# A change to a kernel

A Trainium2 kernel in raw Bass. Each change is traced through the code before it is run; then its result is given, and at the end why.

## The inputs

From the reference program:

~~~python
D_MODEL = 2048
BATCH = 1
SEQ = 512
DEPTH = 1
DEC_BATCH = 1
DEC_SEQ = 64
PAST_LEN = 512
CHUNK = 64
HEAD_DIM = 128
D_A = D_MODEL // 2
N_BLOCKS_A = D_A // HEAD_DIM
H_B = D_MODEL // 4 // HEAD_DIM
H_C = D_MODEL // 4 // HEAD_DIM
D_B = H_B * HEAD_DIM
D_C = H_C * HEAD_DIM
D_MIX = D_A + D_B + D_C
CONV_W = 4
LRU_C = 8.0
N_PREV_CHUNKS = 8
BAND = N_PREV_CHUNKS * CHUNK
REL_CLIP = 256
N_REL = 2 * REL_CLIP + 1
D_FF = 4 * D_MODEL
D_IN = 2 * D_A + 3 * D_B + 3 * D_C + H_C
SPLITS = (D_A, 2 * D_A, 2 * D_A + D_B, 2 * D_A + 2 * D_B, 2 * D_A + 3 * D_B,
          2 * D_A + 3 * D_B + D_C, 2 * D_A + 3 * D_B + 2 * D_C, 2 * D_A + 3 * D_B + 3 * D_C)
ALPHA = (2 * DEPTH) ** 0.25
BETA = (8 * DEPTH) ** -0.25
Q_BLOCK = 128
SCALE = HEAD_DIM ** -0.5
LN_EPS = 1e-5
NEG = -1e30
kernel_name = "hybrid_streaming_encoder_step"
~~~

The reference program's inputs, by name, type and shape:

~~~text
x_prompt: float32 [1, 512, 2048]
x_sample: float32 [1, 64, 2048]
state_conv: float32 [1, 1, 3, 1024]
state_lru: float32 [1, 1, 1024]
cache_band_k: float32 [1, 1, 512, 4, 128]
cache_band_v: float32 [1, 1, 512, 4, 128]
cache_fox_k: float32 [1, 1, 512, 4, 128]
cache_fox_v: float32 [1, 1, 512, 4, 128]
cache_fox_logf: float32 [1, 1, 512, 4]
w_in: float32 [1, 2048, 5124]
w_conv: float32 [1, 4, 1024]
b_conv: float32 [1, 1024]
w_rg_a: float32 [1, 8, 128, 128]
b_rg_a: float32 [1, 1024]
w_rg_x: float32 [1, 8, 128, 128]
b_rg_x: float32 [1, 1024]
lru_lambda: float32 [1, 1024]
rel_bias: float32 [1, 4, 513]
b_forget: float32 [1, 4]
g_mix: float32 [1, 2048]
w_out: float32 [1, 2048, 2048]
ln1_g: float32 [1, 2048]
ln1_b: float32 [1, 2048]
w_up: float32 [1, 2048, 8192]
w_down: float32 [1, 8192, 2048]
ln2_g: float32 [1, 2048]
ln2_b: float32 [1, 2048]
~~~

## The kernel

This version passes the check below. Parts that the changes do not touch are left out, as marked.

~~~python
import concourse.bass as bass
from concourse import mybir
from contextlib import ExitStack
F32, F32R = mybir.dt.float32, mybir.dt.float32r
ALU, ACT, AX = mybir.AluOpType, mybir.ActivationFunctionType, mybir.AxisListType
D, SEQ, DEC, PAST, HD, DA, DFF = 2048, 512, 64, 512, 128, 1024, 8192
TOK, HALF = SEQ + DEC, (SEQ + DEC) // 2
KT = D // 128
NA = DA // 128
NH = 4
CONV = 4
NREL, CLIP = 513, 256
# ... lines 13 to 17 left out
UK, UC = 8, 256
N_IB, N_I = 10, 20
IN_A = ((0, 0), (0, 1), (1, 0), (1, 1)) + tuple((j, g) for g in range(2, 8) for j in range(2)) + ((0, 8), (0, 9), (1, 8), (1, 9))
I_SNAP, I_C00, I_SIG, I_POST, I_COMBO, I_F = N_IB, N_IB, 3 * N_IB, 5 * N_IB, 4, 5
# ... lines 22 to 28 left out
N_SUPER, N_BLOCK = 3, 4
U_SUPER = 7 * N_BLOCK
N_O2, N_1A, N_1B, N_S = 2 * G_O2, 2 * G_1A, 2 * G_1B, 2 * G_S
N_F = N_S + N_SUPER * U_SUPER
N_E = N_F + 5 + 4 * N_BLOCK
# ... lines 34 to 39 left out
LOADS_F = LOADS_S + 3 * N_SUPER
POSTS_F = 6 * (N_ALL - N_BLOCK) + 6
C_O1 = 0
C_O2 = C_O1 + 8
SHIFT = (8, -8)
P_BANK = (6, 7, 4, 5, 6)
# ... lines 46 to 53 stand in the diff
CW = 580
S_AT = SEQ + CONV - 1
S_LEN = [128, 256, 384, SEQ, PAST + DEC]
S_OFF = [0, 128, 384, 768, 1280]
S_ALL = sum(S_LEN)
BW = 640
REV = BW - 1 - CLIP
# ... lines 61 to 68 stand in the diff
            return ctx.enter_context(nc.sbuf_tensor(name, shape, dt))
        def sem(name):
            return ctx.enter_context(nc.semaphore(name))
        class Region:
            def __init__(self):
                self.stack = ExitStack()
            def sb(self, name, shape, dt=F32):
                return self.stack.enter_context(nc.sbuf_tensor(name, shape, dt))
# ... lines 77 to 81 left out
        ident = sb("ident", [128, 128])
        ones = sb("ones", [128, 128])
# ... lines 84 to 87 left out
        last = sb("last", [128, 64])
        sb("behind_last", [64, 128])
        eps = sb("eps", [128, 1])
# ... lines 91 to 95 left out
        RST = sb("row_rstd", [128, 6])
# ... lines 97 to 102 left out
        M = r.sb("band_bias", [128, NH, BW])
        r.close()
        r = Region()
        BF = r.sb("fox_bias", [128, S_ALL])
# ... lines 107 to 112 left out
        CQ = [r.sb(f"c_tile{q}", [128, 2, HALF]) for q in range(2)]
# ... lines 114 to 116 left out
        ST = r.sb("row_stats", [128, 6, 8, 6])
# ... lines 118 to 120 left out
        A10_0, A11_0, A10_1F, SIG2F = (r.sb(n, [128, UK, UC]) for n in ("a10_even", "a11_even", "a10_odd_last", "sigma_last"))
        r.close()
        r = Region()
        E4 = r.sb("x1_e4", [128, KT, TOK], F32R)
# ... lines 125 to 131 stand in the diff
        r.close()
        R = sb("resid", [128, KT, TOK])
        r = Region()
        YH = r.sb("y_hi", [128, KT, TOK], F32R)
# ... lines 136 to 144 left out
        HE6, HB01, HE1 = (r.sb(f"h_{n}", [128, UK, HALF]) for n in ("e6", "b01", "e1"))
        r.close()
        r = Region()
        GR, BR, GQ = r.sb("ln2_g_rows", [128, D]), r.sb("ln2_b_rows", [128, D]), r.sb("ln2_g_quarters", [128, QC4])
# ... lines 149 to 151 left out
        S = r.sb("scores", [128, S_ALL])
# ... lines 153 to 167 left out
        YL = r.sb("y_lo", [128, KT, TOK], F32R)
# ... lines 169 to 172 left out
        r.close()
        r = Region()
        r.sb("x1_e7_hi_too", [128, UK * HALF])
# ... lines 176 to 182 stand in the diff
        r.close()
        r = Region()
        r.sb("h_e7_hi", [128, UK, HALF])
# ... lines 186 to 189 left out
        RAWX = [r.sb(f"raw_extra{s}", [128, UK, UC]) for s in range(2)]
# ... lines 191 to 231 left out
        Y1 = r.sb("y_1", [128, KT, HALF])
        r.close()
        sb("region_h", [128, KT * TOK])
        SSA = sb("ss_a", [128, TOK])
        FRAW = sb("w_forget", [128, KT, NH])
        LZ = sb("lz", [128, 4, NA])
        SUM8 = sb("sum_parts", [2 * NH + 1, NH])
# ... lines 239 to 245 stand in the diff
        A00, S10, S11 = RAW[0], [A10_0, A10_1], [A11_0, RAW[1]]
        HE4, HB10_E = R[:, UK:KT, 0:HALF], R[:, UK:KT, HALF:TOK]
        X1 = dict(b00=R[:, 0:UK, 0:HALF], b01=R[:, 0:UK, HALF:TOK], b10=R[:, UK:KT, 0:HALF], b11=R[:, UK:KT, HALF:TOK])
        HSD = nc.dram_tensor("h_scratch", [N_SB, 128, UK, HALF], F32).ap()
        VS = nc.dram_tensor("v_scratch", [N_ALL, 128, 2, HALF], F32).ap()
        YD = nc.dram_tensor("down_scratch", [2, 128, KT, HALF], F32).ap()
# ... lines 252 to 259 left out
        unit_done = sem("unit_done")
# ... lines 261 to 264 left out
        wf_in, wf_zero, wf_hi, wf_lo = sem("w_forget_in"), sem("w_forget_tail"), sem("w_forget_hi"), sem("w_forget_lo")
# ... lines 266 to 275 left out
        a_done, ti_done, th_done, gi_done = sem("a_done"), sem("ti_done"), sem("th_done"), sem("gi_done")
        xc_done, gp_done, gg_done = sem("first_tap_done"), sem("gelu_poly_done"), sem("gelu_gg_done")
        m2_done, sq_done = sem("m2_done"), sem("sq_done")
        y_done, ss_done = sem("y_done"), sem("ss_done")
# ... lines 280 to 285 left out
        ysq, yss, y_mm, y_sd, y_g = (sem(n) for n in ("ysq", "yss", "y_mm", "y_sd", "y_g"))
# ... lines 287 to 291 left out
        ln_sum, ln_mean, ln_xc, ln_sq, ln_ss, ln_var, ln_sd, ln_rs, ln_scaled, x1_done = (
            sem(f"ln1_{n}") for n in ("sum", "mean", "centred", "squared", "sumsq", "variance", "sd", "rstd", "scaled", "done"))
        xs_out, combo = sem("x1_out"), sem("x1_combination")
        f_hi, f_lo = sem("x1_hi"), sem("x1_lo")
# ... lines 296 to 303 left out
        y0_in = [sem(f"down_rest_in{b}") for b in range(4)]
        part_in = [sem(f"part_in{p}") for p in range(4)]
        vd_out, cd_out = ([sem(f"down_{n}{q}") for q in range(2)] for n in ("v_out", "c_out"))
        d_m0, d_ev = sem("down_first_tile"), [sem(f"down_added{m}") for m in range(2)]
        gb_in, rows_t, rows_c = sem("gain_shift_in"), sem("rows_t"), sem("rows_c")
        stats_done, row_sd, row_rs = sem("stats_done"), sem("row_sd"), sem("row_rstd")
        row_g, row_y, rs_diag = (sem(n) for n in ("row_gain", "row_y", "rstd_diagonal"))
# ... lines 311 to 319 stand in the diff
                self.eng, self.s, self.n, self.base, self.stack = eng, s, 0, 0, []
            def __call__(self, ins):
                ins.then_inc(self.s, 1)
                self.n += 1
                self.eng.wait_ge(self.s, self.base + self.n)
            def enter(self, i, per, times):
                self.stack.append((self.n, self.base, per, times))
# ... lines 327 to 455 left out
        def block_f(b):
            return N_SB + N_BLOCK * N_SUPER + b, N_F + 5 + 4 * b, POSTS_F + 5 * b
        def raw_e(v):
            return RAW[v % 2], raw_in[v % 2], 16 * (LOADS_F + 2 + v // 2 + 1)
        def tile_e(v):
            return 4 * P_E[v][1] + 2 * P_E[v][0]
# ... lines 462 to 468 stand in the diff
            return vd_out[b % 2], 16 * (5 * su + 3 + b // 2)
        def c_free(i, su, b):
            return cd_out[i], 16 * (7 * su + 3 + b)
        block = ctx.enter_context(nc.Block())
        @block.sync
        def _(sp):
# ... lines 475 to 496 left out
            sp.wait_ge(combo, 4)
            sp.wait_ge(f_lo, 4)
# ... lines 499 to 784 left out
            sp.dma_start(HB10_F[:, :, :], h_factor(1, 0, su)).then_inc(part_in[3], 16)
            sp.wait_ge(unit_done, n + 2 + 3)
            sp.wait_ge(lo_done, N_E + 3)
            weights_e(2)
            load_y0(1)
            for v in range(3, 7):
                sp.wait_ge(lo_done, N_E + v - 2 + 3)
# ... lines 792 to 810 stand in the diff
        def _(act):
            chain = Chain(act, act_c)
            load_piece(act, 0, 0)
            def hi_in(u, src):
                act.wait_ge(unit_done, u + 1)
                act.activation(WH[u % 2][:, :, :], src[:, :, :], ACT.Copy).then_inc(hi_done, 1)
# ... lines 817 to 819 left out
            def factor_hi_in(F, src, n):
                act.wait_ge(combo, n)
                act.activation(F[0][:, :, :], src, ACT.Copy).then_inc(f_hi, 1)
            def snapshot_in(a):
# ... lines 824 to 829 left out
                act.activation(VV[q][:, :, :], PS[:, b:b + 2, 0:HALF], ACT.Copy).then_inc(snap, 1)
                act.wait_ge(snap, g + 1)
                act.dma_start(VIN[g], VV[q][:, :, :]).then_inc(va_out[q], 16)
            def store_c00(g):
                act.wait_ge(c00_add, g + 1)
                act.dma_start(in_rows(0, g, 0), CQ[g % 2][:, :, :]).then_inc(ca_out[g % 2], 16)
# ... lines 836 to 845 left out
            for a in range(4, N_I):
# ... lines 847 to 856 left out
                if a == 5:
                    act.wait_ge(vec_t, 1)
                    act.activation(VT1[:, :], PS[:, 6, 0:96], ACT.Copy).then_inc(vec_done, 1)
# ... lines 860 to 1068 left out
            def deviation_c(h):
                act.wait_ge(y_mm, 2 + h)
                act.activation(QR[:, HALF * h:HALF * h + HALF], PS[:, 6 + h, 0:HALF], ACT.Sqrt, bias=eps[:, :],
                               scale=1.0 / (NH * HD)).then_inc(y_sd, 1)
# ... lines 1073 to 1087 left out
            def squares(p, h):
# ... lines 1089 to 1100 left out
            def hi_1a(a):
                buf, landed, count = raw_1a(a)
# ... lines 1103 to 1194 left out
            def hi_a(su, a):
                buf, landed, count = raw_a(su, a)
# ... lines 1197 to 1244 left out
            def first_products(su):
                A = phase_a(su)
                g, _ = sb_down(su, 0)
                for a in range(8):
# ... lines 1249 to 1261 left out
                    act.activation(tile[:, :, :], PS[:, b:b + 2, 0:HALF], ACT.Copy).then_inc(snap, 1)
                    for n, (F, raw) in enumerate(((F7, HE7[:, :, :]), (F6, HE6[:, :, :]), (F5, HE1[:, :, :]), (F4, HE4))):
                        if a == n:
                            act.wait_ge(combo, I_COMBO + 4 * su + 5 + n)
# ... lines 1266 to 1273 left out
            for a in range(5):
# ... lines 1275 to 1283 left out
                act.activation(tile[:, :, :], PS[:, b:b + 2, 0:HALF], ACT.Copy).then_inc(snap, 1)
                if a < 3:
                    act.wait_ge(combo, I_COMBO + 4 * su + 5 + a)
                    factor_hi((F7, F6, F5)[a], (HE7, HE6, HE1)[a][:, :, :])
            def hi_e(v):
                buf, landed, count = raw_e(v)
                act.wait_ge(landed, count)
                act.wait_ge(unit_done, N_E + v + 1)
                act.activation(WH[(v + 1) % 2][:, :, :], buf[:, :, :], ACT.Copy).then_inc(hi_done, 1)
            for b in range(N_BLOCK):
# ... lines 1294 to 1300 left out
                else:
                    hi_e(0)
                    hi_e(1)
                    act.wait_ge(combo, I_COMBO + 4 * su + 8)
                    factor_hi(F4F, HE1[:, :, :])
            def rows_copy(s):
# ... lines 1307 to 1316 stand in the diff
            def row_centred(h, t, n):
                act.wait_ge(row_rs, n)
                r = row_tile(h, t)
# ... lines 1320 to 1350 stand in the diff
            for s, n in ((lo_done, 2), (hi_done, 1), (unit_done, 2), (ev[0], 1), (ev[1], 1), (pv_done, 2), (yv, 1), (bf_done, 1),
                         (va_out[0], 16), (va_out[1], 16), (ca_out[0], 16), (ca_out[1], 16), (c_out[0], 16), (c_out[1], 16),
                         (v_out[1], 16), (d_ev[0], 1), (d_ev[1], 1), (raw_in[0], 32), (raw_in[1], 32)):
                dve.sem_inc(s, n)
            chain(dve.memset(eps[:, :], EPS))
            def lo_in(u, src):
                dve.wait_ge(hi_done, u + 2)
                dve.tensor_tensor(WL[u % 2][:, :, :], src[:, :, :], WH[u % 2][:, :, :].bitcast(F32), ALU.subtract).then_inc(lo_done, 1)
            def first_quarter_in(a):
# ... lines 1360 to 1364 left out
                dve.tensor_tensor(CQ[q][:, :, :], PS[:, b:b + 2, 0:HALF], VV[q][:, :, :], ALU.add).then_inc(c00_add, 1)
            def factor_lo_in(F, src, n):
                dve.wait_ge(f_hi, n)
                dve.tensor_tensor(F[1][:, :, :], src, F[0][:, :, :].bitcast(F32), ALU.subtract).then_inc(f_lo, 1)
            def combine_in(out, a, b, n, minus=False):
                if minus:
                    dve.scalar_tensor_tensor(out, a, -1.0, b, ALU.mult, ALU.subtract).then_inc(combo, 1)
                else:
                    dve.tensor_tensor(out, a, b, ALU.subtract).then_inc(combo, 1)
                dve.wait_ge(combo, n)
# ... lines 1375 to 1579 left out
            def head(hc):
                q, h, par = hc // NH, hc % NH, hc % 2
                def score(i):
                    n = DEC if i == 4 else 128
                    dve.wait_ge(sc, hc * 5 + (i + 1))
                    if q:
                        dve.wait_ge(bf_done, 5 * h + i + 2)
                        bias = BF[0:n, S_OFF[i]:S_OFF[i] + S_LEN[i]]
                    else:
                        at = 0 if i == 4 else 512 - 128 * i
                        bias = one(M, h)[0:n, at:at + S_LEN[i]]
# ... lines 1591 to 1676 left out
            def add_out(v, m):
                h, u = divmod(v, 8)
                dve.wait_ge(*((unit_done, N_O2 + v + 3) if m else (o_m0, v + 1)))
                at = R[:, 2 * u + m, HALF * h:HALF * h + HALF]
# ... lines 1681 to 1683 left out
            def wide(ap):
                return ap.unsqueeze(1).to_broadcast([128, 4, HALF])
# ... lines 1686 to 1843 left out
            def factor_rest(F, raw, n):
                dve.wait_ge(f_hi, I_F + n)
                dve.tensor_tensor(F[1][:, :, :], raw[:, :, :], F[0][:, :, :].bitcast(F32), ALU.subtract).then_inc(f_lo, 1)
# ... lines 1847 to 1987 left out
            def lo_e(v):
                buf, _, _ = raw_e(v)
                dve.wait_ge(hi_done, N_E + v + 2)
                dve.tensor_tensor(WL[(v + 1) % 2][:, :, :], buf[:, :, :], WH[(v + 1) % 2][:, :, :].bitcast(F32), ALU.subtract).then_inc(lo_done, 1)
            for b in range(N_BLOCK):
# ... lines 1993 to 2006 left out
                dve.tensor_tensor(CQ[0][:, :, :], PS[:, 2:4, 0:HALF], VV[q][:, :, :], ALU.add).then_inc(post, 1)
# ... lines 2008 to 2016 left out
                dve.scalar_tensor_tensor(CQ[1][:, :, :], PS[:, 4:6, 0:HALF], -1.0, CQ[0][:, :, :], ALU.mult, ALU.subtract).then_inc(post, 1)
                dve.scalar_tensor_tensor(VV[q][:, :, :], PS[:, 4:6, 0:HALF], -1.0, VV[q][:, :, :], ALU.mult, ALU.subtract).then_inc(post, 1)
# ... lines 2019 to 2021 left out
                else:
                    dve.wait_ge(part_in[0], 16 * (su + 3))
                    dve.wait_ge(post, I_POST + p + 3)
                    dve.tensor_tensor(Y1[:, 14:16, :], Y1[:, 14:16, :], CQ[1][:, :, :], ALU.add).then_inc(y1_added, 1)
                    lo_e(0)
                dve.wait_ge(unit_done, n + 3 + 3)
                dve.tensor_tensor(CQ[0][:, :, :], PS[:, 6:8, 0:HALF], CQ[0][:, :, :], ALU.add).then_inc(post, 1)
                if not final:
                    lo_1b(n + 5, 0, S10F[q])
                else:
                    dve.wait_ge(post, I_POST + p + 5)
                    dve.tensor_tensor(Y1[:, 12:14, :], Y1[:, 12:14, :], CQ[0][:, :, :], ALU.add).then_inc(y1_added, 1)
# ... lines 2034 to 2040 stand in the diff
                for t in range(2):
                    st = dve.bn_stats(out=ST[:, 3 * h + t, u, :], in_=row_tile(h, t)[:, UC * u:UC * u + UC])
# ... lines 2043 to 2049 stand in the diff
                chain(mv)
                chain(dve.bn_aggr(out=MV[0:32, 3 * h + 2, :], in_=ST[0:32, 3 * h + 2, :, :]))
                for q in range(1, 4):
                    dve.tensor_copy(MV[32 * q:32 * q + 32, 3 * h + 2, :], MV[0:32, 3 * h + 2, :])
                for t in range(2):
                    mv = dve.bn_aggr(out=MV[:, 3 * h + t, :], in_=ST[:, 3 * h + t, :, :])
                mv.then_inc(stats_done, 1)
                dve.wait_ge(stats_done, STATS + n)
            def gain(h, t, c):
                r = row_tile(h, t)[:, c]
                dve.scalar_tensor_tensor(r, r, MV[:, 3 * h + t, 0:1], (GQ if t == 2 else GR)[:, c], ALU.subtract, ALU.mult).then_inc(row_g, 1)
            def shift(n, h, t, c):
                r = row_tile(h, t)[:, c]
                dve.wait_ge(row_g, n)
                dve.scalar_tensor_tensor(r, r, RST[:, 3 * h + t:3 * h + t + 1], (BQ if t == 2 else BR)[:, c], ALU.mult, ALU.add).then_inc(row_y, 1)
            def row_rstd(n, h):
                dve.wait_ge(row_sd, ROW_SD + n)
                dve.reciprocal(RST[:, 3 * h:3 * h + 3], RST[:, 3 * h:3 * h + 3]).then_inc(row_rs, 1)
# ... lines 2068 to 2118 stand in the diff
            chain(pool.memset(ident[:, :], 0.0))
            pool.affine_select(out=ident[:, :], in_=ident[:, :], compare_op=ALU.not_equal, fill=1.0, base=0,
                               pattern=[[-1, 128]], channel_multiplier=1).then_inc(const_done, 1)
            pool.memset(ones[:, :], 1.0).then_inc(const_done, 1)
            pool.memset(FW[:, 2 * NH * KT:].bitcast(F32), 0.0).then_inc(wf_zero, 1)
# ... lines 2124 to 2136 left out
            for dst, at, src in rows:
                v = src.rearrange("a (t p) -> (a t) p", p=128)
                pool.dma_start(dst[at:at + v.shape[0], :], v).then_inc(vec_in, 16)
            pool.dma_start(LF[:, 4:8, :], fox_logf.rearrange("(j p) h -> p j h", p=128)).then_inc(vec_in, 16)
            pool.dma_start(SUM8[2 * NH:2 * NH + 1, :], b_forget).then_inc(vec_in, 16)
# ... lines 2142 to 2159 left out
            def gelu_arg(i):
                pool.wait_ge(gp_done, i + 1)
                settle(pool)
                pool.tensor_tensor(AA[:, 0:TOK], AA[:, 0:TOK], GT[:, :], ALU.mult).then_inc(gi_done, 1)
# ... lines 2164 to 2195 left out
            for h in range(NH):
                pool.wait_ge(fb_in, 16 * (h + 1))
                for i in range(5):
                    n = DEC if i == 4 else 128
                    src = flat(FB)[0:n, SEQ:SEQ + PAST + DEC] if i == 4 else flat(FB)[:, 0:S_LEN[i]]
                    at = BF[0:n, S_OFF[i]:S_OFF[i] + S_LEN[i]]
# ... lines 2202 to 2207 left out
            for k in range(KT):
                pool.wait_ge(o_ev[k % 2], k // 2 + 1)
                if k == 0:
                    pool.tensor_copy(NS[:, :], R[:, 0, 0:HALF]).then_inc(ln_sum, 1)
                else:
                    pool.tensor_tensor(NS[:, :], NS[:, :], R[:, k, 0:HALF], ALU.add).then_inc(ln_sum, 1)
                pool.wait_ge(ln_sum, k + 1)
            pool.wait_ge(snap, I_SNAP + 4)
            for h in range(2):
                c = slice(HALF * h, HALF * h + HALF)
                for p in range(4):
                    pool.wait_ge(x1_done, KT * h + 4 * p + 4)
# ... lines 2220 to 2227 left out
            for su in range(N_SUPER):
# ... lines 2229 to 2240 left out
                for b in range(N_BLOCK):
                    g, _ = sb_down(su, b)
                    for count, i, l, tile, out in ((9, 1, 1, CQ[1], cd_out[1]), (11, 0, 1, CQ[0], cd_out[0]), (12, 1, 0, VV[b % 2], vd_out[b % 2])):
                        pool.wait_ge(post, I_POST + 6 * g + count)
                        add_rows(b, i, l, tile, out)
            for a, (j, b) in enumerate(P_F):
                pool.wait_ge(snap, I_SNAP + 2 * N_SB + 8 * N_SUPER + a + 1)
# ... lines 2248 to 2250 left out
                else:
                    pool.wait_ge(*((cd_out[0], 16 * (7 * N_SUPER + 2)) if b else (vd_out[0], 16 * (5 * N_SUPER + 2))))
                add_rows(b, 0, 0, tile, out)
            for b in range(N_BLOCK):
                _, _, p = block_f(b)
                for count, i, l, tile, out in ((3, 1, 1, CQ[1], cd_out[1]), (4, 1, 0, VV[b % 2], vd_out[b % 2]), (5, 0, 1, CQ[0], cd_out[0])):
                    if b < N_BLOCK - 1 or l == 0:
# ... lines 2258 to 2279 stand in the diff
            for _ in range(12):
                pe.transpose(PS[:, 3, 0:128], ident[:, :], ident[:, :])
            def block_product(s, m, k, F, bank, first, final, again=False):
                a, b = WH[s][:, k, 128 * m:128 * m + 128], WL[s][:, k, 128 * m:128 * m + 128]
                for n, (w, x) in enumerate(((a, F[0]), (a, F[1]), (b, F[0]))):
# ... lines 2285 to 2291 left out
            def z_products(n):
# ... lines 2293 to 2295 left out
                else:
                    pe.wait_ge(f_lo, 3)
                for p in range(2):
                    for k in range(KT):
                        F = ((F1, F2), (F7, F3))[n][k // UK]
# ... lines 2301 to 2477 left out
            def lower(v, m, ks):
# ... lines 2479 to 2596 left out
            def first_products(su):
                for a, (j, b) in enumerate(P_A):
                    pe.wait_ge(lo_done, su * U_SUPER + (N_S + a + 3))
                    if a < 2:
                        pe.wait_ge(f_lo, I_F + su * 7 + (8 + a))
# ... lines 2602 to 2612 left out
            for a, (j, b) in enumerate(P_F):
                pe.wait_ge(lo_done, N_F + a + 3)
                if a < 2:
                    pe.wait_ge(f_lo, I_F + su * 7 + 9)
# ... lines 2617 to 2622 left out
            for b in range(N_BLOCK):
                g, n, p = block_f(b)
                for j, (F, bank, before) in enumerate(((F6, 0, 1), (F5, 2, 2), (F7, 4, 4), (F3, 6, 5))):
                    pe.wait_ge(lo_done, n + j + 3)
                    if b == 0:
                        pe.wait_ge(f_lo, I_F + su * 7 + (11, 12, 13, 13)[j])
# ... lines 2629 to 2637 left out
            def rows_transposed(s):
                h, u = STEPS[s]
                b = 4 + 2 * (s % 2)
                if s < 2:
                    for i in range(3):
                        pe.wait_ge(part_in[i], 16 * (su + (4, 3, 3)[i]))
# ... lines 2644 to 2660 stand in the diff
                pe.wait_ge(lo_done, N_E + v + 3)
                if v == 3:
                    pe.wait_ge(f_lo, I_F + su * 7 + 14)
                for m in range(2):
                    if v < 2:
                        pe.wait_ge(post, I_POST + p + (2 if m else 1))
                    else:
# ... lines 2668 to 2699 stand in the diff
    import concourse.bacc as _bacc
    from concourse.bass_utils import run_bass_kernel_spmd as _run
    nc = _bacc.Bacc("TRN2", target_bir_lowering=False, num_devices=1)
    tokens = _np.concatenate([inputs["x_prompt"].reshape(SEQ, D), inputs["x_sample"].reshape(DEC, D)])
    laid_out = {"x": tokens.reshape(TOK, KT, 128).transpose(2, 1, 0)}
# ... lines 2705 to 2710 stand in the diff
        rows, columns = w.shape[-2] // (128 * UK), w.shape[-1] // UC
        laid_out[name] = w.reshape(rows, UK, 128, columns, UC).transpose(0, 3, 2, 1, 4)
    arrays, args = {}, []
    for name in _INS:
        a = _np.ascontiguousarray(laid_out[name] if name in laid_out else inputs[name]).reshape(_IN_SHAPES[name])
        arrays[f"in_{name}"] = a
        args.append(nc.dram_tensor(f"in_{name}", a.shape, F32, kind="ExternalInput").ap())
    for name, shape in _OUT_SHAPES.items():
# ... lines 2719 to 2721 left out
    rows = out["out_projected"].reshape(2 * NA + 6 * NH, 128, TOK).transpose(2, 0, 1)
    lru = out["out_lru"].reshape(128, 2, NA).transpose(1, 2, 0)
    def part(r, t, n):
# ... lines 2725 to 2730 stand in the diff
~~~

## The check

Each version is built for the chip and then run in the instruction-level simulator with its race detector on. The run must end, and the outputs must be finite and agree with the reference within bounds. A version can fail by a data race, a semaphore race, a deadlock, NaN or inf, wrong values, a read of memory that it has not written, or a refusal by the build. The simulator fills memory that was never written with NaN and refuses most reads of bytes that still belong to an earlier tile.

## Change 1, to the kernel above

~~~diff
--- before.py
+++ after.py
@@ -46,8 +46,11 @@
 BLK = UK * HALF
 ROW_T = ((0, 128), (128, 128), (256, 32))
 QC4 = D // 4
-STEPS = [(1, u) for u in range(8)] + [(0, u) for u in (2, 4, 6, 0, 1, 3, 5, 7)]
-AFTER = (((0,), (1,)), ((2,), (3, 4)), ((5,), (6,)), ((7,), (8,)), ((9,), (10,)), ((11,), (12,)), ((13,), (14,)))
+STEPS = [(1, u) for u in range(8)]
+AFTER = (((0, 1), (2, 3)), ((4, 5), (6, 7)))
+EARLY = ((4, 6), (8, 10))
+OUT_ORDER = (0, 2, 12, 4, 6, 14, 8, 10)
+N_EARLY = 4 * 128
 P_F = ((0, 0), (0, 1), (0, 2), (0, 3), (1, 0))
 P_E = ((0, 1), (0, 2), (0, 3), (1, 0), (1, 1), (1, 2), (1, 3))
 XW = 584
@@ -61,8 +64,8 @@
 EW = 768
 def encoder_step(nc, x, state_conv, state_lru, band_k, band_v, fox_k, fox_v, fox_logf,
                  w_in, w_f, w_conv, b_conv, w_ra, b_ra, w_rx, b_rx, lam, rel_bias, b_forget, g_mix, w_out,
-                 ln1_g, ln1_b, w_up, w_down, ln2_g, ln2_b,
-                 y_prompt, y_sample, IN, lru, p_fl, s_fl):
+                 ln1_g, ln1_b, w_up, w_down, ln2_g, ln2_b, ln2_columns,
+                 y_first, y_rest, IN, lru, p_fl, s_fl):
     ctx = ExitStack()
     with ctx:
         def sb(name, shape, dt=F32):
@@ -125,7 +128,8 @@
         r.close()
         r = Region()
         ROWS_1 = r.sb("y_rows_1", [128, 2, D])
-        ROWQ = [r.sb(f"y_rows_rest_{h}", [128, QC4]) for h in range(2)]
+        ROWQ = r.sb("y_rows_rest", [128, QC4])
+        r.sb("y_rows_gap_too", [128, QC4])
         BQ = r.sb("ln2_b_quarters", [128, QC4])
         r.sb("y_rows_gap", [128, QC4])
         HB10_F = r.sb("h_b10_last", [128, UK, HALF])
@@ -176,7 +180,7 @@
         X1A = [r.sb(f"x1_alpha{n}", [128, 4, HALF]) for n in range(2)]
         r.close()
         r = Region()
-        Y0, ROWS_0 = r.sb("y_0", [128, KT, HALF]), r.sb("y_rows_0", [128, 2, D])
+        Y0, SQ0 = r.sb("y_0", [128, KT, HALF]), r.sb("y_0_squared", [128, KT, HALF])
         r.close()
         r = Region()
         F7, F3 = ([r.sb(f"x1_{n}_{p}", [128, UK, HALF], F32R) for p in ("hi", "lo")] for n in ("e7", "b11"))
@@ -239,7 +243,10 @@
         gelu0, half = sb("gelu_0", [128, 1]), sb("half", [128, 1])
         PS = ctx.enter_context(nc.psum_tensor("psum", [128, 8, 512], F32))
         PSF = PS[:, :, :].rearrange("p b c -> p (b c)")
-        DIAG = [HB10_F[:, k, 0:128] for k in range(2)]
+        DIAG = HB10_F[:, 1, 0:128]
+        SD0, RS0, DSQ, VAR0, NDELTA = (HB10_F[:, k, :] for k in range(2, 7))
+        SUM0, DSUM = CQ
+        G2, B2 = last[:, 16:32], last[:, 32:48]
         F4 = [E4[:, UK:KT, HALF:TOK], E4[:, UK:KT, 0:HALF]]
         QB, QC, QT, QR = YF[:, KT - 1, :], QF[0], KF[0], VF[0]
         S10F, F4F = [A10_0, A10_1F], F5
@@ -311,9 +318,13 @@
         out_rows, out_rows_p = sem("out_rows"), sem("out_rows_first")
         x1_in, ya_out, ysq_a, ya_in, s4_in = y0_in, row_sd, rs_diag, (y1_added, stats_done), xs_out
         row_z = snap
+        l2_sum, l2_mm, l2_d, l2_sq, l2_fold, l2_var, l2_sd, l2_rs, l2_z = ln_sum, ln_mean, ln_xc, ln_sq, ln_ss, ln_var, ln_sd, ln_rs, ln_scaled
+        SUM_2, MM_2, D_2, SQ_2, FOLD_2, VAR_2, SD_2, RS_2, Z_2 = 18, 2, 8, 4, 6, 2, 2, 2, 8
+        l2_part, l2_n, l2_c, l2_cp, l2_zp, l2_out = gi_done, ysq, yss, ss_done, wf_zero, sq_done
+        PART_2, N_2, C_2, CP_2, ZP_2, OUT_2 = 8, 9, 5, 8, 3, 8
         piece_in = [stores, out_rows] + [sem(f"w_piece_in{p}") for p in (2, 3)]
         piece_mm = sem("w_piece_multiplied")
-        Y0_IN, STORED, GB_IN, DIAG_AT, ROW_SD, STATS = 16 + 16, 32, 160, 1 + NA, 16 * NA, 16
+        Y0_IN, STORED, GB_IN, DIAG_AT, ROW_SD, STATS = 16 + 16, 32, 16 * 11, 1 + NA, 16 * NA, 16
         ROW_Z = I_SNAP + 2 * N_SB + 8 * N_SUPER + len(P_F)
         class Chain:
             def __init__(self, eng, s):
@@ -462,7 +473,7 @@
         def tile_f(a):
             return tile_a(N_SUPER, a, 0) if a < 4 else (CQ[a % 2], cd_out[a % 2], 16 * (7 * N_SUPER + 2))
         def row_tile(h, t):
-            return ROWQ[h][:, :] if t == 2 else (ROWS_0, ROWS_1)[h][:, t, :]
+            return ROWQ[:, :] if t == 2 else ROWS_1[:, t, :]
         def rest_at(u):
             return slice(32 * (u // 2), 32 * (u // 2) + 32), slice(UC * (u % 2), UC * (u % 2) + UC)
         def v_free(su, b):
@@ -792,19 +803,23 @@
                 weights_e(v)
                 if v < 6:
                     load_y0((v - 1) % 4)
+                if v == 4:
+                    sp.wait_ge(combo, I_COMBO + 4 * su + 8)
+                    sp.dma_start(GR[:, :], ln2_g.to_broadcast([128, D])).then_inc(gb_in, 16)
+                    sp.dma_start(BR[:, :], ln2_b.to_broadcast([128, D])).then_inc(gb_in, 16)
+                    for q in range(4):
+                        p, c = slice(32 * q, 32 * q + 32), slice(QC4 * q, QC4 * q + QC4)
+                        sp.dma_start(GQ[p, :], ln2_g[:, c].to_broadcast([32, QC4])).then_inc(gb_in, 16)
+                        sp.dma_start(BQ[p, :], ln2_b[:, c].to_broadcast([32, QC4])).then_inc(gb_in, 16)
+                    sp.dma_start(last[:, 16:48], ln2_columns.rearrange("p n k -> p (n k)")).then_inc(gb_in, 16)
             sp.wait_ge(row_y, 1)
-            sp.dma_start(y_prompt[288:416, :], ROWS_1[:, 0, :]).then_inc(out_rows, 16)
-            sp.wait_ge(rows_c, 16 + 4)
-            sp.dma_start(y_prompt[416:512, :], ROWS_1[0:96, 1, :]).then_inc(out_rows, 16)
-            sp.dma_start(y_sample[0:32, :], ROWS_1[96:128, 1, :]).then_inc(out_rows, 16)
-            sp.wait_ge(row_y, 2)
-            for q in range(4):
-                sp.dma_start(y_prompt[256:288, QC4 * q:QC4 * q + QC4], ROWQ[0][32 * q:32 * q + 32, :]).then_inc(out_rows, 16)
-            for c in range(2):
-                at = slice(D // 2 * c, D // 2 * c + D // 2)
-                sp.wait_ge(row_y, 2 + c + 1)
-                sp.dma_start(y_prompt[0:128, at], ROWS_0[:, 0, at]).then_inc(out_rows, 16)
-            sp.wait_ge(out_rows, 16 * 13 + STORED)
+            sp.dma_start(y_rest[0:128, :], ROWS_1[:, 0, :]).then_inc(out_rows, 16)
+            sp.wait_ge(rows_c, 8 + 4)
+            sp.dma_start(y_rest[128:256, :], ROWS_1[:, 1, :]).then_inc(out_rows, 16)
+            for n, k in enumerate(OUT_ORDER):
+                sp.wait_ge(l2_out, OUT_2 + 2 * n + 2)
+                sp.dma_start(y_first[:, k:k + 2, :], Y0[:, k:k + 2, :]).then_inc(out_rows, 16)
+            sp.wait_ge(out_rows, 16 * 10 + STORED)
             sp.wait_ge(out_rows_p, 16 * 4)
             sp.wait_ge(stores, 16 * 3 + STORED)
         @block.scalar
@@ -1307,10 +1322,9 @@
                 h, u = STEPS[s]
                 c, b = slice(UC * u, UC * u + UC), 4 + 2 * (s % 2)
                 act.wait_ge(rows_t, s + 1)
-                big = (ROWS_0, ROWS_1)[h][:, 0:2, c]
-                act.activation(big, PS[:, b, :].rearrange("p (t c) -> p t c", t=2), ACT.Copy)
+                act.activation(ROWS_1[:, 0:2, c], PS[:, b, :].rearrange("p (t c) -> p t c", t=2), ACT.Copy)
                 p, c = rest_at(u)
-                act.activation(ROWQ[h][p, c], PS[0:32, b + 1, 0:UC], ACT.Copy).then_inc(rows_c, 1)
+                act.activation(ROWQ[p, c], PS[0:32, b + 1, 0:UC], ACT.Copy).then_inc(rows_c, 1)
             def row_sds(n, h):
                 act.wait_ge(stats_done, STATS + n)
                 act.activation(RST[:, 3 * h:3 * h + 3], MV[:, 3 * h:3 * h + 3, 1], ACT.Sqrt, bias=eps[:, :]).then_inc(row_sd, 1)
@@ -1320,31 +1334,50 @@
                 act.activation(r, r, ACT.Identity, bias=NM[:, 3 * h + t:3 * h + t + 1], scale=RST[:, 3 * h + t:3 * h + t + 1]).then_inc(row_z, 1)
             def rstd_diagonal(h, n):
                 act.wait_ge(row_rs, n)
-                act.activation(DIAG[h], ident[:, :], ACT.Identity, scale=RST[:, 3 * h + 1:3 * h + 2]).then_inc(rs_diag, 1)
-            def tile_copy(n, h, c):
-                act.wait_ge(rows_t, 16 + n + 1)
-                act.activation((ROWS_0, ROWS_1)[h][:, 1, 512 * c:512 * c + 512], PS[:, 4 * (1 - h) + c, :], ACT.Copy).then_inc(rows_c, 1)
+                act.activation(DIAG, ident[:, :], ACT.Identity, scale=RST[:, 3 * h + 1:3 * h + 2]).then_inc(rs_diag, 1)
+            def tile_copy(c):
+                act.wait_ge(rows_t, 8 + c + 1)
+                act.activation(ROWS_1[:, 1, 512 * c:512 * c + 512], PS[:, c, :], ACT.Copy).then_inc(rows_c, 1)
+            def y0_square(k, n, *ready):
+                for s, count in ready:
+                    act.wait_ge(s, count)
+                act.activation(SQ0[:, k:k + n, :], Y0[:, k:k + n, :], ACT.Square).then_inc(l2_sq, 1)
             for v in range(7):
-                if v == 5:
+                if v == 4:
                     rstd_diagonal(1, 2)
                     row_centred(1, 2, 2)
-                for s in AFTER[v][0]:
+                for s in AFTER[v][0] if v < 2 else ():
                     rows_copy(s)
                 if v < 5:
                     hi_e(v + 2)
-                for s in AFTER[v][1]:
+                for s in AFTER[v][1] if v < 2 else ():
                     rows_copy(s)
-                if v == 4:
+                if v == 2:
+                    y0_square(4, 2, (l2_d, D_2 + 1))
+                elif v == 3:
                     row_sds(1, 1)
-            rows_copy(15)
-            row_sds(2, 0)
+                    y0_square(8, 2, (l2_d, D_2 + 2))
+                    y0_square(12, 2, (l2_d, D_2 + 3))
+                elif v == 4:
+                    y0_square(0, 4, (l2_d, D_2 + 4))
+                    y0_square(6, 2, (d_ev[0], 1 + 5), (d_ev[1], 1 + 5))
+                elif v == 5:
+                    y0_square(10, 2, (d_ev[0], 1 + 6), (d_ev[1], 1 + 6))
+                elif v == 6:
+                    y0_square(14, 1, (d_ev[0], 1 + 7))
+                    y0_square(15, 1, (d_ev[1], 1 + 7))
+            act.wait_ge(l2_mm, MM_2 + 2)
+            act.activation(NDELTA, PS[:, 5, 0:HALF], ACT.Copy, scale=-1.0 / D).then_inc(l2_n, 1)
+            act.wait_ge(l2_n, N_2 + 1)
+            act.activation(DSQ, NDELTA, ACT.Square).then_inc(l2_n, 1)
+            act.wait_ge(l2_var, VAR_2 + 1)
+            act.activation(SD0, VAR0, ACT.Sqrt, bias=eps[:, :]).then_inc(l2_sd, 1)
             for c in range(4):
-                tile_copy(c, 1, c)
-            rstd_diagonal(0, 3)
-            for c in range(4):
-                tile_copy(4 + c, 0, c)
-                act.wait_ge(rows_c, 20 + c + 1)
-                act.dma_start(y_prompt[128:256, 512 * c:512 * c + 512], ROWS_0[:, 1, 512 * c:512 * c + 512]).then_inc(out_rows, 16)
+                tile_copy(c)
+            for k in OUT_ORDER:
+                act.wait_ge(*((l2_zp, ZP_2 + 1 + (k - 12) // 2) if k >= 12 else (l2_z, Z_2 + 1 + k // 4)))
+                for t in range(k, k + 2):
+                    act.activation(Y0[:, t, :], Y0[:, t, :], ACT.Identity, bias=B2[:, t:t + 1], scale=G2[:, t:t + 1]).then_inc(l2_out, 1)
         @block.vector
         def _(dve):
             chain = Chain(dve, dve_c)
@@ -2034,7 +2067,6 @@
                     dve.wait_ge(part_in[3], 16 * (2 * su + 3))
                     combine(HE1[:, :, :], HE1[:, :, :], HB10_F[:, :, :], 4 * su + 8, minus=True)
                     lo_e(1)
-                    factor_rest(F4F, HE1, 7 * su + 14)
             def row_stats(s):
                 h, u = STEPS[s]
                 dve.wait_ge(rows_c, s + 1)
@@ -2043,7 +2075,7 @@
                 chain(st)
             def rest_stats(h, n, s):
                 dve.wait_ge(rows_c, s + 1)
-                chain(dve.bn_stats(out=ST[:, 3 * h + 2, n, :], in_=ROWQ[h][:, UC * n:UC * n + UC]))
+                chain(dve.bn_stats(out=ST[:, 3 * h + 2, n, :], in_=ROWQ[:, UC * n:UC * n + UC]))
             def row_means(n, h):
                 for q in range(1, 4):
                     mv = dve.tensor_copy(ST[0:32, 3 * h + 2, 2 * q:2 * q + 2, :], ST[32 * q:32 * q + 32, 3 * h + 2, 0:2, :])
@@ -2068,51 +2100,87 @@
                 dve.wait_ge(row_rs, 2 * n - 1)
                 if h:
                     dve.scalar_tensor_tensor(NM[:, 3:6], MV[:, 3:6, 0], -1.0, RST[:, 3:6], ALU.mult, ALU.mult).then_inc(row_rs, 1)
-            def add_y0(v):
+            def add_y0(v, m):
                 i, b = P_E[v]
+                dve.wait_ge(*((unit_done, N_E + v + 3) if m else (d_m0, v + 1)))
+                dve.wait_ge(y0_in[b], Y0_IN)
+                if v >= 4:
+                    dve.wait_ge(l2_d, D_2 + v - 3)
+                at = Y0[:, tile_e(v) + m, :]
+                dve.tensor_tensor(at, at, PS[:, 2 * m + v % 2, 0:HALF], ALU.subtract if i else ALU.add).then_inc(d_ev[m], 1)
+            def y0_shifted(n, b):
+                dve.wait_ge(l2_mm, MM_2 + 1)
+                dve.wait_ge(y0_in[b], Y0_IN)
                 for m in range(2):
-                    dve.wait_ge(*((unit_done, N_E + v + 3) if m else (d_m0, v + 1)))
-                    dve.wait_ge(y0_in[b], Y0_IN)
-                    at = Y0[:, tile_e(v) + m, :]
-                    dve.tensor_tensor(at, at, PS[:, 2 * m + v % 2, 0:HALF], ALU.subtract if i else ALU.add).then_inc(d_ev[m], 1)
-            for v in range(4):
-                add_y0(v)
-                lo_e(v + 2)
-                for s in ((0,), (1, 2), (3, 4, 5), (6, 7))[v]:
-                    row_stats(s)
+                    dve.wait_ge(d_ev[m], 1 + (b if b else 4))
+                t = Y0[:, 4 * b:4 * b + 4, :]
+                dve.scalar_tensor_tensor(t, wide(PS[:, 4, 0:HALF]), -1.0 / N_EARLY, t, ALU.mult, ALU.add).then_inc(l2_d, 1)
+                dve.wait_ge(l2_d, D_2 + n)
+            def y0_centred(k, n, count):
+                t = Y0[:, k:k + n, :]
+                dve.tensor_tensor(t, t, NDELTA.unsqueeze(1).to_broadcast([128, n, HALF]), ALU.add).then_inc(l2_c, 1)
+            def y0_scaled(k, centred, n):
+                t = Y0[:, k:k + 4, :]
+                dve.wait_ge(l2_c, C_2 + centred)
+                dve.tensor_tensor(t, t, wide(RS0), ALU.mult).then_inc(l2_z, 1)
+            add_y0(0, 0)
+            add_y0(0, 1)
+            lo_e(2)
+            for s in range(4):
+                row_stats(s)
+            add_y0(1, 0)
+            add_y0(1, 1)
+            lo_e(3)
+            for s in range(4, 8):
+                row_stats(s)
             for n in range(2):
                 rest_stats(1, n, 6 + n)
+            add_y0(2, 0)
+            add_y0(2, 1)
+            y0_shifted(1, 1)
+            lo_e(4)
             row_means(1, 1)
-            add_y0(4)
+            add_y0(3, 0)
+            y0_shifted(2, 2)
+            add_y0(3, 1)
+            lo_e(5)
+            y0_shifted(3, 3)
+            row_rstd(1, 1)
+            add_y0(4, 0)
+            y0_shifted(4, 0)
+            add_y0(4, 1)
             lo_e(6)
-            row_stats(8)
-            row_rstd(1, 1)
             dve.wait_ge(gb_in, GB_IN)
             gain(1, 0, slice(0, D))
-            add_y0(5)
-            row_stats(9)
-            row_stats(10)
+            add_y0(5, 0)
             shift(1, 1, 0, slice(0, D))
-            row_stats(11)
-            row_stats(12)
-            rest_stats(0, 0, 11)
-            row_stats(13)
-            add_y0(6)
+            add_y0(5, 1)
             gain(1, 1, slice(0, D))
-            row_stats(14)
-            row_stats(15)
-            rest_stats(0, 1, 15)
-            row_means(2, 0)
-            lower, upper = slice(0, D // 2), slice(D // 2, D)
-            gain(0, 1, lower)
-            row_rstd(2, 0)
-            gain(0, 1, upper)
-            gain(0, 2, slice(0, QC4))
-            gain(0, 0, lower)
-            gain(0, 0, upper)
-            shift(5, 0, 2, slice(0, QC4))
-            shift(6, 0, 0, lower)
-            shift(7, 0, 0, upper)
+            add_y0(6, 0)
+            dve.wait_ge(l2_part, PART_2 + 1)
+            chain(dve.tensor_tensor(DSUM[:, 0, :], DSUM[:, 0, :], DSUM[:, 1, :], ALU.add))
+            dve.wait_ge(d_ev[0], 1 + 7)
+            dve.tensor_tensor(DSUM[:, 0, :], DSUM[:, 0, :], Y0[:, 14, :], ALU.add).then_inc(l2_fold, 1)
+            dve.wait_ge(l2_part, PART_2 + 2)
+            chain(dve.tensor_tensor(SQ0[:, 4, :], SQ0[:, 4, :], SQ0[:, 5, :], ALU.add))
+            dve.wait_ge(l2_sq, SQ_2 + 7)
+            dve.tensor_tensor(SQ0[:, 4, :], SQ0[:, 4, :], SQ0[:, 14, :], ALU.add).then_inc(l2_fold, 1)
+            add_y0(6, 1)
+            dve.wait_ge(l2_n, N_2 + 1)
+            y0_centred(0, 4, 1)
+            dve.wait_ge(l2_n, N_2 + 2)
+            dve.wait_ge(l2_mm, MM_2 + 3)
+            dve.scalar_tensor_tensor(VAR0, PS[:, 6, 0:HALF], 1.0 / D, DSQ, ALU.mult, ALU.subtract).then_inc(l2_var, 1)
+            y0_centred(4, 1, 2)
+            dve.wait_ge(l2_sd, SD_2 + 1)
+            dve.reciprocal(RS0, SD0).then_inc(l2_rs, 1)
+            dve.wait_ge(l2_rs, RS_2 + 1)
+            y0_scaled(0, 1, 1)
+            y0_centred(5, 3, 3)
+            y0_scaled(4, 3, 2)
+            y0_centred(10, 2, 4)
+            dve.wait_ge(l2_cp, CP_2 + 3)
+            y0_scaled(8, 4, 3)
         @block.gpsimd
         def _(pool):
             chain = Chain(pool, pool_c)
@@ -2258,22 +2326,51 @@
                         pool.wait_ge(post, I_POST + p + count)
                         add_rows(b, i, l, tile, out)
             pool.wait_ge(combo, I_COMBO + 4 * N_SUPER + 8)
-            pool.wait_ge(unit_done, N_E + 2 + 3)
-            pool.dma_start(GR[:, :], ln2_g.to_broadcast([128, D])).then_inc(gb_in, 16)
-            pool.dma_start(BR[:, :], ln2_b.to_broadcast([128, D])).then_inc(gb_in, 16)
+            pool.wait_ge(f_hi, I_F + 7 * N_SUPER + 14)
+            pool.tensor_tensor(F4F[1][:, :, :], HE1[:, :, :], F4F[0][:, :, :].bitcast(F32), ALU.subtract).then_inc(f_lo, 1)
+            def arrived(v):
+                for m in range(2):
+                    pool.wait_ge(d_ev[m], 1 + v + 1)
+            def added(out, a, b):
+                return pool.tensor_tensor(out, a, b, ALU.add)
+            def y0(k):
+                return Y0[:, k:k + 2, :]
+            squares = SQ0[:, 4:6, :]
+            total = DSUM[:, :, :]
+            arrived(1)
+            chain(added(SUM0[:, :, :], *(Y0[:, a:b, :] for a, b in EARLY)))
+            added(SUM0[:, 0, :], SUM0[:, 0, :], SUM0[:, 1, :]).then_inc(l2_sum, 1)
+            pool.wait_ge(l2_sq, SQ_2 + 2)
+            chain(added(squares, squares, SQ0[:, 8:10, :]))
+            pool.wait_ge(l2_sq, SQ_2 + 3)
+            chain(added(squares, squares, SQ0[:, 12:14, :]))
+            pool.wait_ge(l2_d, D_2 + 4)
+            chain(added(total, y0(12), y0(0)))
+            chain(added(total, total, y0(2)))
+            pool.wait_ge(l2_sq, SQ_2 + 4)
+            chain(added(squares, squares, SQ0[:, 0:2, :]))
+            chain(added(squares, squares, SQ0[:, 2:4, :]))
+            arrived(4)
+            chain(added(total, total, y0(6)))
+            pool.wait_ge(l2_sq, SQ_2 + 5)
+            chain(added(squares, squares, SQ0[:, 6:8, :]))
+            pool.wait_ge(gb_in, GB_IN)
+            pool.wait_ge(row_z, ROW_Z + 1)
+            chain(pool.tensor_tensor(ROWQ[:, :], ROWQ[:, :], GQ[:, :], ALU.mult))
+            arrived(5)
+            added(total, total, y0(10)).then_inc(l2_part, 1)
+            pool.wait_ge(l2_sq, SQ_2 + 6)
+            added(squares, squares, SQ0[:, 10:12, :]).then_inc(l2_part, 1)
+            chain(pool.tensor_tensor(ROWQ[:, :], ROWQ[:, :], BQ[:, :], ALU.add))
             for q in range(4):
-                p, c = slice(32 * q, 32 * q + 32), slice(QC4 * q, QC4 * q + QC4)
-                pool.dma_start(GQ[p, :], ln2_g[:, c].to_broadcast([32, QC4])).then_inc(gb_in, 16)
-                pool.dma_start(BQ[p, :], ln2_b[:, c].to_broadcast([32, QC4])).then_inc(gb_in, 16)
-            def gain_and_shift(h, n):
-                r = ROWQ[h][:, :]
-                pool.wait_ge(row_z, ROW_Z + n)
-                chain(pool.tensor_tensor(r, r, GQ[:, :], ALU.mult))
-                chain(pool.tensor_tensor(r, r, BQ[:, :], ALU.add))
-            pool.wait_ge(gb_in, GB_IN)
-            gain_and_shift(1, 1)
-            for q in range(4):
-                pool.dma_start(y_sample[32:64, QC4 * q:QC4 * q + QC4], ROWQ[1][32 * q:32 * q + 32, :]).then_inc(out_rows_p, 16)
+                pool.dma_start(y_rest[256:288, QC4 * q:QC4 * q + QC4], ROWQ[32 * q:32 * q + 32, :]).then_inc(out_rows_p, 16)
+            pool.wait_ge(l2_n, N_2 + 1)
+            for n, k in enumerate((12, 14, 8)):
+                pool.tensor_tensor(y0(k), y0(k), NDELTA.unsqueeze(1).to_broadcast([128, 2, HALF]), ALU.add).then_inc(l2_cp, 1)
+            pool.wait_ge(l2_rs, RS_2 + 1)
+            for n, k in enumerate((12, 14)):
+                pool.wait_ge(l2_cp, CP_2 + n + 1)
+                pool.tensor_tensor(y0(k), y0(k), RS0.unsqueeze(1).to_broadcast([128, 2, HALF]), ALU.mult).then_inc(l2_zp, 1)
         @block.tensor
         def _(pe):
             pe.wait_ge(const_done, 3)
@@ -2644,17 +2741,12 @@
                     pe.wait_ge(post, I_POST + POSTS_F + 5 * (N_BLOCK - 1) + 4 + s)
                 else:
                     pe.wait_ge(rows_c, s - 1)
-                if s == 11:
-                    pe.wait_ge(y0_in[0], Y0_IN)
-                elif h == 0:
-                    for m in range(2):
-                        pe.wait_ge(d_ev[m], s - (8 if s < 11 else 9) + 2)
-                elif u >= 6:
+                if u >= 6:
                     pe.wait_ge(y1_added, 16 + 2)
                 for n, (t0, w) in enumerate(ROW_T):
                     for m in range(2):
                         at = 256 * (n % 2) + 128 * m
-                        tt = pe.transpose(PS[0:w, b + n // 2, at:at + 128], (Y0, Y1)[h][:, 2 * u + m, t0:t0 + w], ident[:, :])
+                        tt = pe.transpose(PS[0:w, b + n // 2, at:at + 128], Y1[:, 2 * u + m, t0:t0 + w], ident[:, :])
                 tt.then_inc(rows_t, 1)
             _, _, p = block_f(N_BLOCK - 1)
             for v, (i, _) in enumerate(P_E):
@@ -2668,32 +2760,39 @@
                         pe.wait_ge(d_ev[m], v)
                     mm = half_products((v + 1) % 2, m, F4F if i else F2, 2 * m + v % 2)
                     mm.then_inc(unit_done if m else d_m0, 1)
-                    for s in AFTER[v][m]:
+                    for s in AFTER[v][m] if v < 2 else ():
                         rows_transposed(s)
-            rows_transposed(15)
-            for m in range(2):
-                pe.wait_ge(d_ev[m], len(P_E) + 1)
+                    if (v, m) == (2, 0):
+                        pe.wait_ge(rows_c, 7)
+                        pe.wait_ge(l2_sum, SUM_2 + 1)
+                        pe.matmul(PS[:, 4, 0:HALF], ones[:, :], SUM0[:, 0, :], start=True, stop=True).then_inc(l2_mm, 1)
+            pe.wait_ge(l2_fold, FOLD_2 + 1)
+            pe.matmul(PS[:, 5, 0:HALF], ones[:, :], DSUM[:, 0, :], start=True, stop=False)
+            pe.wait_ge(d_ev[1], 1 + len(P_E))
+            pe.matmul(PS[:, 5, 0:HALF], ones[:, :], Y0[:, 15, :], start=False, stop=True).then_inc(l2_mm, 1)
+            pe.wait_ge(rows_c, 8)
+            pe.wait_ge(l2_fold, FOLD_2 + 2)
+            pe.matmul(PS[:, 6, 0:HALF], ones[:, :], SQ0[:, 4, :], start=True, stop=False)
+            pe.wait_ge(l2_sq, SQ_2 + 8)
+            pe.matmul(PS[:, 6, 0:HALF], ones[:, :], SQ0[:, 15, :], start=False, stop=True).then_inc(l2_mm, 1)
             pe.wait_ge(gb_in, GB_IN)
-            for h in (1, 0):
-                if h == 0:
-                    pe.wait_ge(rows_c, 16)
-                for c in range(4):
-                    pe.matmul(PS[:, 4 * (1 - h) + c, :], ident[:, :], BR[:, 512 * c:512 * c + 512], start=True, stop=False)
-                pe.wait_ge(rs_diag, DIAG_AT + 1 - h)
-                for c in range(4):
-                    pe.wait_ge(row_g, 2 if h else 3 if c < 2 else 4)
-                    pe.matmul(PS[:, 4 * (1 - h) + c, :], DIAG[h], (ROWS_0, ROWS_1)[h][:, 1, 512 * c:512 * c + 512], start=False, stop=True).then_inc(rows_t, 1)
+            for c in range(4):
+                pe.matmul(PS[:, c, :], ident[:, :], BR[:, 512 * c:512 * c + 512], start=True, stop=False)
+            pe.wait_ge(rs_diag, DIAG_AT)
+            pe.wait_ge(row_g, 2)
+            for c in range(4):
+                pe.matmul(PS[:, c, :], DIAG, ROWS_1[:, 1, 512 * c:512 * c + 512], start=False, stop=True).then_inc(rows_t, 1)
 _INS = ["x", "state_conv", "state_lru", "cache_band_k", "cache_band_v", "cache_fox_k", "cache_fox_v",
         "cache_fox_logf", "w_in", "w_forget", "w_conv", "b_conv", "w_rg_a", "b_rg_a", "w_rg_x", "b_rg_x", "lru_lambda", "rel_bias",
-        "b_forget", "g_mix", "w_out", "ln1_g", "ln1_b", "w_up", "w_down", "ln2_g", "ln2_b"]
+        "b_forget", "g_mix", "w_out", "ln1_g", "ln1_b", "w_up", "w_down", "ln2_g", "ln2_b", "ln2_columns"]
 _IN_SHAPES = {
     "x": (128, KT, TOK), "state_conv": (CONV - 1, DA), "state_lru": (1, DA),
     "cache_band_k": (NH, HD, PAST), "cache_band_v": (NH, 128, 4, HD), "cache_fox_k": (NH, HD, PAST),
     "cache_fox_v": (NH, 128, 4, HD), "cache_fox_logf": (PAST, NH), "w_in": (2, F_COL // UC, 128, UK, UC), "w_forget": (128, KT, NH), "w_conv": (CONV, DA),
     "b_conv": (1, DA), "w_rg_a": (NA, HD, HD), "b_rg_a": (1, DA), "w_rg_x": (NA, HD, HD), "b_rg_x": (1, DA),
     "lru_lambda": (1, DA), "rel_bias": (NH, NREL), "b_forget": (1, NH), "g_mix": (1, D), "w_out": (2, D // UC, 128, UK, UC),
-    "ln1_g": (1, D), "ln1_b": (1, D), "w_up": (2, DFF // UC, 128, UK, UC), "w_down": (8, D // UC, 128, UK, UC), "ln2_g": (1, D), "ln2_b": (1, D)}
-_OUT_SHAPES = {"y_prompt": (SEQ, D), "y_sample": (DEC, D), "projected": (2 * NA + 6 * NH, 128, TOK), "lru": (128, 2 * NA),
+    "ln1_g": (1, D), "ln1_b": (1, D), "w_up": (2, DFF // UC, 128, UK, UC), "w_down": (8, D // UC, 128, UK, UC), "ln2_g": (1, D), "ln2_b": (1, D), "ln2_columns": (128, 2, KT)}
+_OUT_SHAPES = {"y_first": (128, KT, HALF), "y_rest": (HALF, D), "projected": (2 * NA + 6 * NH, 128, TOK), "lru": (128, 2 * NA),
                "p_logf": (SEQ, NH), "s_logf": (DEC, NH)}
 def kernel(**inputs):
     import numpy as _np
@@ -2705,6 +2804,7 @@
     for name in ("band", "fox"):
         laid_out[f"cache_{name}_k"] = inputs[f"cache_{name}_k"].reshape(PAST, NH, HD).transpose(1, 2, 0)
         laid_out[f"cache_{name}_v"] = inputs[f"cache_{name}_v"].reshape(4, 128, NH, HD).transpose(2, 1, 0, 3)
+    laid_out["ln2_columns"] = _np.stack([inputs[f"ln2_{n}"].reshape(KT, 128).T for n in "gb"], axis=1)
     w_in = inputs["w_in"].reshape(D, D_IN)
     laid_out["w_forget"] = w_in[:, F_COL:].reshape(KT, 128, NH).transpose(1, 0, 2)
     for name, w in (("w_in", w_in[:, 0:F_COL]), ("w_out", inputs["w_out"]), ("w_up", inputs["w_up"]), ("w_down", inputs["w_down"])):
@@ -2725,6 +2825,7 @@
         conv = rows[t.stop - CONV + 1:t.stop, 0:NA].reshape(1, 1, CONV - 1, DA)
         heads = [rows[t, 2 * NA + NH * i:2 * NA + NH * i + NH].reshape(1, 1, n, NH, HD) for i in (1, 2, 4, 5)]
         return [conv, lru[r].reshape(1, 1, DA)] + heads + [out[("out_p_logf", "out_s_logf")[r]].reshape(1, 1, n, NH)]
-    returned = [out["out_y_prompt"].reshape(1, SEQ, D), out["out_y_sample"].reshape(1, DEC, D)]
+    y = _np.concatenate([out["out_y_first"].reshape(128, KT, HALF).transpose(2, 1, 0).reshape(HALF, D), out["out_y_rest"].reshape(HALF, D)])
+    returned = [y[0:SEQ].reshape(1, SEQ, D), y[SEQ:TOK].reshape(1, DEC, D)]
     returned += part(0, slice(0, SEQ), SEQ) + part(1, slice(SEQ, TOK), DEC)
     return tuple(_np.ascontiguousarray(a) for a in returned)
~~~

### Trace

1. The diff in order.
- Constants: `STEPS` falls to the 8 row steps of half 1. `AFTER` covers v=0,1. `EARLY`, `OUT_ORDER` and `N_EARLY` are new.
- Signature: `ln2_columns` in, `y_first` and `y_rest` out.
- Buffers: one `ROWQ`; `SQ0` replaces `ROWS_0`; `DIAG`, `SD0`, `RS0`, `DSQ`, `VAR0`, `NDELTA` lie in `HB10_F`; `SUM0`, `DSUM` are `CQ`; `G2`, `B2` lie in `last`.
- Semaphores: old ones reused as `l2_*` with bases; `GB_IN` becomes 176.
- SP: gain/shift loads at v==4, then stores. ACT: squares, delta, sd, gain/shift. DVE: `add_y0` split by m, shift, folds, variance, scaling.
- Pool: `F4F` low part, sums, `ROWQ` gain/shift, centring. PE: three sum matmuls in banks 4, 5, 6; bias/diagonal matmuls in 0..3.
- Host: column layout and reassembly.

2. Layouts. `Y0[p,k,t]` is channel 128k+p, and `transpose(2, 1, 0).reshape(HALF, D)` gives that order. `y_rest` takes 128+128+32 rows, matching `ROW_T`. `ln2_columns` is (128,2,16), 32 columns for `last[:,16:48]`. The printed lru output has 16 columns; other use of `last` is left out. Layouts agree.

3. DMA counts. `gb_in`: 2+8+1 = 11, so 176. `out_rows`: 1+1+8 = 10, matching `16 * 10 + STORED`. The Pool queue posts four.

4. Does `SQ0` overwrite something live? `Y0`+`SQ0` is 36,864 bytes, and the `F7`/`F3` region that follows it from the same base is 4*9,216 = 36,864. Data live beside F3 cannot lie there. F3 is last multiplied in `block_f`; the first square waits `l2_d`, reached after PE is in v=2. TensorE matmuls complete in program order, as the Trainium skill's TensorE page says, so F3 is finished.

5. `ROWQ` moves to bytes 16384..18432 of its region, beside `ROWS_1`, written by the same rows_copy. `HB10_F` keeps its offset through `y_rows_gap_too`. Its scratch is written after `combo` 8, where its last printed reader, the combine into HE1, ended: `row_rs` follows that DVE instruction.

6. `F4F[1]` on Pool. It waits `combo` for HE1 and `f_hi` at `I_F + 7 * N_SUPER + 14`, the removed DVE wait. ACT issued that hi write after `hi_e(1)`, which waits `unit_done` N_E+2, so F5's products are over. PE still needs `f_lo` at v==3. Closed.

7. Row loop. v=0 transposes 0,1 then 2,3; v=1 does 4,5 then 6,7. Step 3 needs `rows_c` 2, given by copy 1 before `hi_e(2)`. `hi_e(2)` needs v=0's `unit_done`, issued before steps 2,3. At v=1, steps 6,7 follow the `unit_done` that `hi_e(3)` needs. No cycle.

8. Early mean. `tile_e` gives 4,8,12,2,6,10,14. `arrived(1)` waits 3 = initial 1 + v=0,1, so tiles 4,5,8,9 are final: 512 channels, `N_EARLY`. The bank 4 matmul waits `rows_c` 7, which frees step 6's bank. `y0_shifted` waits `l2_mm`, after Pool has read tiles 4 and 8. Its waits `1 + (b if b else 4)` are 2,3,4,5, covering v=0,1,2,3. Later adds v=4,5,6 wait D_2+1,2,3: blocks 1,2,3. Tile 2 is added before block 0's shift. Correct.

9. The total omits 4,5,8,9. Their shifted sum across 512 channels is zero, so this is right. It includes 12,13; 0..3; 6,7; 10,11 and, after folding, 14; PE adds 15. Squares cover 4,5,8,9,12,13,0..3,6,7,10,11, then 14 and 15. `SQ_2` waits 2..8 match eight square calls. Variance is sum/D minus delta squared; the numbers agree.

10. Does centring overwrite Y0 too early? DVE waits `l2_part` and `l2_sq` 7 before `y0_centred(0, 4, 1)`; Pool has read 0..3 by then. Pool writes 14,15 after `l2_n` 1; ACT's queue is strict FIFO and has the square of 15 ahead of NDELTA, and PE read 15 before `l2_mm` 2. `y0_scaled(8, 4, 3)` waits C_2+4 and CP_2+3, covering 10,11 and 8,9. ACT's final waits map k//4 to 1,2,3 and 12,14 to ZP 1,2. All closed.

11. PSUM. Bank 5 follows `rows_c` 7, bank 6 follows 8. Banks 0..3 were last read by `add_y0` at v=5,6; PE waits `d_ev[1]` 8 and `l2_fold` 1, behind `add_y0(6, 0)`. One 512-column fp32 matmul fills one bank. Pool touches no PSUM, and each DVE operation has one PSUM input, as the Trainium skill's PSUM page requires.

12. Deadlock around v=4..6. ACT's `row_centred` needs `row_rs` 2 from DVE after `y0_shifted(3,3)`; ACT's `row_sds` precedes the squares that wait on those shifts. `hi_e(6)` needs PE v=4, whose `lo_e(4)` is issued. DVE's fold needs Pool `arrived(5)` (d_ev 7, already issued) and `l2_sq` 7 (d_ev[0] 8, issued). `add_y0(6, 1)` follows, then PE. `row_z` comes before ACT `hi_e(6)`. No cycle. Who gates G2/B2 on ACT? DVE and Pool both waited `gb_in` before `l2_z` and `l2_zp`.

13. Are the gain loads too early? The removed Pool wait was `unit_done` N_E+2+3, v=2 finished. SP at v==4 has `lo_done` N_E+5, meaning v=0 finished, plus `combo` 8. PE still reads F2 for v=1,2. GR+BR+GQ is 18,432 bytes, the size of HE6+HB01, or of F2's two parts. The HE6 region stands just ahead of this one with the same base; F2's place is not shown. HE6 would be dead by the last combine, and the kept `combo` wait fits that overlay. BQ keeps its offset, in the old E4 span whose data was dead when `HB10_F` was loaded. Nothing printed shows an overlap with F2; this stays a residual risk of a race.

14. Reused semaphore bases: `gi_done` 8 fits NA gelu calls. Others depend on left-out increments; none printed contradicts them.

15. Weighing: the dataflow, counts and banks close. The riskiest new access is the SP load of GR/BR/GQ without the old unit wait, closed as far as printed by `sp.wait_ge(combo, I_COMBO + 4 * su + 8)`. A data race there is the leading alternative. The forecast is a pass.

Verdict before the run: it passes the check (chance of passing: 75 in 100).

### Result

The version passed the check. It also gave the right result on a Trainium2 chip.

## Why change 1 passed

A near version failed with a data race:

~~~text
PsumBankConflict: PSUM bank conflict (core 0): Activation READ(psum) and the earlier DVE READ(psum) both use PSUM bank 5, partitions 0-31, and nothing orders them: the earlier instruction is DVE instruction #1275 and engine Activation is only synchronized with DVE instructions through #1274.
[cut]
~~~

From that version to this one:

~~~diff
--- before.py
+++ after.py
@@ -1369,5 +1369,6 @@
             act.wait_ge(l2_mm, MM_2 + 2)
             act.activation(NDELTA, PS[:, 5, 0:HALF], ACT.Copy, scale=-1.0 / D).then_inc(l2_n, 1)
-            act.activation(DSQ, PS[:, 5, 0:HALF], ACT.Square, scale=1.0 / D).then_inc(l2_n, 1)
+            act.wait_ge(l2_n, N_2 + 1)
+            act.activation(DSQ, NDELTA, ACT.Square).then_inc(l2_n, 1)
             act.wait_ge(l2_var, VAR_2 + 1)
             act.activation(SD0, VAR0, ACT.Sqrt, bias=eps[:, :]).then_inc(l2_sd, 1)
@@ -2117,6 +2118,6 @@
                 dve.wait_ge(l2_d, D_2 + n)
             def y0_centred(k, n, count):
-                t, delta = Y0[:, k:k + n, :], PS[:, 5, 0:HALF].unsqueeze(1).to_broadcast([128, n, HALF])
-                dve.scalar_tensor_tensor(t, delta, -1.0 / D, t, ALU.mult, ALU.add).then_inc(l2_c, 1)
+                t = Y0[:, k:k + n, :]
+                dve.tensor_tensor(t, t, NDELTA.unsqueeze(1).to_broadcast([128, n, HALF]), ALU.add).then_inc(l2_c, 1)
             def y0_scaled(k, centred, n):
                 t = Y0[:, k:k + 4, :]
@@ -2166,5 +2167,5 @@
             dve.tensor_tensor(SQ0[:, 4, :], SQ0[:, 4, :], SQ0[:, 14, :], ALU.add).then_inc(l2_fold, 1)
             add_y0(6, 1)
-            dve.wait_ge(l2_mm, MM_2 + 2)
+            dve.wait_ge(l2_n, N_2 + 1)
             y0_centred(0, 4, 1)
             dve.wait_ge(l2_n, N_2 + 2)
@@ -2778,5 +2779,5 @@
             for c in range(4):
                 pe.matmul(PS[:, c, :], ident[:, :], BR[:, 512 * c:512 * c + 512], start=True, stop=False)
-            pe.wait_ge(rs_diag, DIAG_AT + 1)
+            pe.wait_ge(rs_diag, DIAG_AT)
             pe.wait_ge(row_g, 2)
             for c in range(4):
~~~

The most fragile place is bank 5. After the second sum is complete, ACT, DVE and Pool all need the mean correction. In the passing version only ACT reads that bank: `act.activation(NDELTA, PS[:, 5, 0:HALF], ACT.Copy, scale=-1.0 / D)`. DVE then waits `dve.wait_ge(l2_n, N_2 + 1)` and takes `NDELTA` from SBUF, Pool waits for the same count, and `DSQ` is squared from `NDELTA` after its own wait.

The near version let `y0_centred` read `PS[:, 5, 0:HALF]` after `dve.wait_ge(l2_mm, MM_2 + 2)`, while ACT's two bank 5 reads hung on the same `l2_mm` count. Both engines were released by PE, and neither waited for the other. The message names bank 5, an Activation read and DVE instruction #1275. It does not name the lines; likely #1275 is `y0_centred(0, 4, 1)` and the ACT read is the copy or the square. The diff also lowers PE's wait on `rs_diag` from `DIAG_AT + 1` to `DIAG_AT`; that line is no part of the reported conflict.

The rule is in the message and in the Trainium skill's PSUM page: two engines may not use one bank and quadrant at once, reads against reads included.

The other sum banks keep one reading engine each: DVE reads bank 4 in `y0_shifted` and bank 6 for `VAR0`.

The trace in hindsight. The forecast was right. Step 11 is the nearest to the deciding place, but it checks only when PE may write bank 5, not which engines read it afterwards. Step 10 uses `l2_n` to order writes of `Y0` and does not credit `NDELTA` in SBUF with keeping DVE off the bank. The pass was therefore reached without closing its sharpest risk.

Step 12 is false in "`row_sds` precedes the squares that wait on those shifts": `y0_square(4, 2, (l2_d, D_2 + 1))` at v==2 comes before `row_sds(1, 1)` at v==3. No cycle follows, since that shift needs nothing from `row_sds`. Step 1 miscounts "three sum matmuls": the code issues five, one into bank 4 and two each into banks 5 and 6, for three sums.

Steps 13 and 14 rested on left-out lines. The result settles the doubt about the gain loads over F2 and the doubt about the reused semaphore bases.

To carry over. When a change lets a second engine use a matmul result, list every engine that reads that PSUM bank and find a wait between the readers, because a shared wait on the matmul does not order a ScalarE read against a VectorE read. Copying the value once to SBUF and waiting on that copy removes the pair.
